# A change to a kernel

A Trainium2 kernel in raw Bass. Each change is traced through the code before it is run; then its result is given, and at the end why.

## The inputs

From the reference program:

~~~python
D_MODEL = 1024
BATCH = 1
SEQ = 512
DEPTH = 1
ROPE_THETA = 10000.0
NORM_EPS = 1e-6
GN_EPS = 1e-5
RET_HEADS = 4
RET_DK = 64
RET_DV = 128
RET_CHUNK = 128
NSA_HEADS = 8
NSA_KV_HEADS = 2
NSA_DK = 64
NSA_GROUP = NSA_HEADS // NSA_KV_HEADS
CMP_BLOCK = 32
CMP_STRIDE = 16
CMP_HID = 256
SLC_BLOCK = 64
SLC_TOPK = 16
SLC_LOCAL = 2
WINDOW = 512
NSA_QBLOCK = 128
SEL_BIG = 1e9
NEG = -1e30
D_RET = RET_HEADS * RET_DV
D_NSA = NSA_HEADS * NSA_DK
D_MIX = D_RET + D_NSA
RET_QK = RET_HEADS * RET_DK
NSA_KV = NSA_KV_HEADS * NSA_DK
NSA_GATES = 3 * NSA_HEADS
SPLITS = [RET_QK, RET_QK, D_RET, D_RET, D_NSA] + [NSA_KV] * 6 + [NSA_GATES]
IN_COLS = sum(SPLITS)
D_FF = 2816
CONV_WIDTH = 3
MIX_WIDTH = D_MODEL
HGRN_WIDTH = MIX_WIDTH // 2
CONV_WIDTH_2 = MIX_WIDTH - HGRN_WIDTH
HGRN_HEAD_DIM = 128
HGRN_HEADS = HGRN_WIDTH // HGRN_HEAD_DIM
CONV_GROUPS = 4
CONV_GROUP_DIM = CONV_WIDTH_2 // CONV_GROUPS
CONV_TAPS = 3
CHUNK = 64
IN_COLS_2 = 4 * HGRN_WIDTH + 3 * CONV_WIDTH_2
def setup_inputs(seed=0):
    out = dict(first_inputs(seed))
    for name, value in second_inputs(seed + 1).items():
        if name != "x":
            out[name + "_2"] = value
    return out
def setup_inputs(seed=0):
    import zlib
    import numpy as np
    out = dict(_drawn_inputs(seed))
    spreads = {}
    factors = {'ret_gn_w': 2.928,
     'cmp_k_pos': 44.85,
     'cmp_v_pos': 4.394,
     'norm_ffn_post': 3.514,
     'norm1_w_2': 6.204,
     'hgrn_onorm_w_2': 25.125,
     'conv_onorm_w_2': 64.0,
     'norm2_w_2': 22.139,
     'final_norm_w_2': 7.759}
    for name, (base, spread) in spreads.items():
        noise = np.random.default_rng([zlib.crc32(name.encode()), seed]).standard_normal(out[name].shape)
        drawn = base * np.exp(spread * noise) if base else spread * noise
        out[name] = __import__('jax').numpy.asarray(drawn.astype(out[name].dtype))
    for name, factor in factors.items():
        out[name] = (out[name] * factor).astype(out[name].dtype)
    return out
~~~

## The kernel

This version passes the check below. Parts that the changes do not touch are left out, as marked.

~~~python
from contextlib import ExitStack
import numpy as np
import concourse.bass as bass
from concourse import mybir
F32 = mybir.dt.float32
F32R = mybir.dt.float32r
U32 = mybir.dt.uint32
I32 = mybir.dt.int32
ACT = mybir.ActivationFunctionType
ALU = mybir.AluOpType
AX = mybir.AxisListType.X
P = 128
D = 1024
S = 512
NT = S // P
NK = D // P
# ... lines 17 to 19 left out
RQ, RK, RV, RG, NQ = 0, 256, 512, 1024, 1536
KCM, VCM, KSL, VSL, KWN, VWN, NG = 2048, 2176, 2304, 2432, 2560, 2688, 2816
IN_COLS = 2840
TAIL = IN_COLS - 5 * 512
RH, NH, GR = 4, 8, 2
DK = 64
# ... lines 26 to 41 left out
def constants():
# ... lines 43 to 53 left out
    cols["sin"] = s.reshape(NT, P, DK).transpose(1, 0, 2).reshape(P, -1)
# ... lines 55 to 69 left out
    decay = np.where(x >= 0, np.exp(np.log(gamma)[None, :, None] * np.maximum(x, 0)), 0.0) * DK ** -0.5
# ... lines 71 to 76 left out
CONST_COLS = [("ident", P), ("ones", P), ("cos", NT * DK), ("sin", NT * DK), ("ccos", DK), ("csin", DK),
# ... lines 78 to 86 left out
def build(nc, d):
    const_at, n_const = offsets(CONST_COLS)
    param_at, n_param = offsets(PARAM_COLS)
    with ExitStack() as ctx:
# ... lines 91 to 97 left out
        def sem(name):
            if name not in sems:
                sems[name] = ctx.enter_context(nc.semaphore(name))
            return sems[name]
# ... lines 102 to 105 left out
        HH, HL = HHr.bitcast(F32), HLr.bitcast(F32)
        RAW = sb("RAW", RING * CW)[:, :].rearrange("p (r n) -> p r n", r=RING)
# ... lines 108 to 113 left out
        A = sb("A", 22528)
        PS = ctx.enter_context(nc.psum_tensor("PS", [P, 8, 512], F32))
        def con(name):
            o, w = const_at[name]
            return CON[:, o:o + w]
# ... lines 119 to 121 left out
        used_misc = [0]
        def misc(n):
            used_misc[0] += n
            assert used_misc[0] <= 1024
            return MISC[:, used_misc[0] - n:used_misc[0]]
        ident = con("ident")
        sumsq, rstd = misc(4), misc(4)
# ... lines 129 to 135 stand in the diff
            after(eng, name)
        def after(eng, name):
            eng.wait_ge(sem("phase_ended"), 3 * (PHASE_ENDS.index(name) + 1))
        def link_for(eng, name):
            count = [0]
            def link(ins):
                count[0] += 1
                ins.then_inc(sem(name), 1)
                eng.wait_ge(sem(name), count[0])
# ... lines 145 to 155 left out
        def split_high(act, c, w=CW):
# ... lines 157 to 159 left out
            wait(act, "chunk_used", number(c, 1 - RING))
            nc.scalar.activation(WHr[:, slot(c), 0:w], RAW[:, slot(c), 0:w], ACT.Copy).then_inc(sem("high_done"), 1)
# ... lines 162 to 167 left out
        def mm3(out, L, R, first, last):
            nc.tensor.matmul(out, L[0], R[0], start=first, stop=False)
            nc.tensor.matmul(out, L[0], R[1], start=False, stop=False)
            return nc.tensor.matmul(out, L[1], R[0], start=False, stop=last)
# ... lines 172 to 174 left out
        def mm_t(pe, c, out, tag=None):
            pe.wait_ge(sem("low_done"), number(c, 1))
            wh = WHr[:, slot(c), :].rearrange("p (k n) -> p k n", k=NK)
            wl = WLr[:, slot(c), :].rearrange("p (k n) -> p k n", k=NK)
            for k in range(NK):
                tile_ready(pe, tag, k)
                last = mm3(out, (wh[:, k, :], wl[:, k, :]), (HHr[:, k, :], HLr[:, k, :]), k == 0, k == NK - 1)
            last.then_inc(sem("chunk_used"), 1)
        def mm_n2(pe, c, q, bank, w=512, tag=None):
            pe.wait_ge(sem("low_done"), number(c, 1))
            wh = WHr[:, slot(c), 0:2 * w].rearrange("p (k n) -> p k n", k=2)
            wl = WLr[:, slot(c), 0:2 * w].rearrange("p (k n) -> p k n", k=2)
            for kk in range(2):
                k = 2 * q + kk
                tile_ready(pe, tag, max(k, NT - 1))
                for t in range(NT):
                    ts = slice(t * P, (t + 1) * P)
                    last = mm3(PS[:, bank + t, 0:w], (HHr[:, k, ts], HLr[:, k, ts]), (wh[:, kk, :], wl[:, kk, :]),
                               k == 0, k == NK - 1)
            last.then_inc(sem("chunk_used"), 1)
        def mm_n1(pe, c, L, first, final):
            pe.wait_ge(sem("low_done"), number(c, 1))
            for t in range(NT):
                ts = slice(t * P, (t + 1) * P)
                for h in range(2):
                    hs = slice(h * 512, (h + 1) * 512)
                    last = mm3(PS[:, 2 * t + h, :], (L[0][:, ts], L[1][:, ts]),
# ... lines 202 to 210 left out
        def rms_act(act, link, src, tag, n=NT):
# ... lines 212 to 221 left out
        def rms_dve(dve, link, tag):
            dve.wait_ge(sem("rms_squares"), NORMS.index(tag) + 1)
            nc.vector.tensor_scalar(rstd, sumsq, 1.0 / D, EPS, ALU.mult, ALU.add).then_inc(sem("rms_mean"), 1)
            dve.wait_ge(sem("rms_root"), NORMS.index(tag) + 1)
            link(nc.vector.reciprocal(rstd, rstd))
        def turn_pe(pe, tag, src):
            for k in range(NK):
                for t in range(NT):
                    if k == 0 and src is XN:
                        pe.wait_ge(sem("rows_normed"), NT * ROWED.index(tag) + t + 1)
                    last = nc.tensor.transpose(PS[:, k, t * P:(t + 1) * P], src[:, t, k * P:(k + 1) * P], ident)
                last.then_inc(sem("tile_turned"), 1)
        def turn_dve(dve, link, tag, scale, bias=None, ready=None):
            for k in range(NK):
                n = NK * TURNS.index(tag) + k
                dve.wait_ge(sem("tile_turned"), n + 1)
                wait(dve, "tile_high", n - 1)
                sc = scale(k)
# ... lines 240 to 243 left out
                else:
                    ins = nc.vector.tensor_scalar(TMP[:, k % 2, :], PS[:, k, :], sc, bias(k), ALU.mult, ALU.add)
# ... lines 246 to 249 left out
        def turn_act(act, tag):
            for k in range(NK):
                act.wait_ge(sem("tile_scaled"), NK * TURNS.index(tag) + k + 1)
                nc.scalar.activation(HHr[:, k, :], TMP[:, k % 2, :], ACT.Copy).then_inc(sem("tile_high"), 1)
        def norm_turn(eng, who, tag, link=None, scale=None, bias=None):
# ... lines 255 to 257 left out
            elif who == "dve":
# ... lines 259 to 262 left out
                turn_dve(eng, link, tag, scale, bias)
# ... lines 264 to 267 left out
        def add_rows(eng, weigh):
            first = row_count[0]
            row_count[0] += NT
            for t in range(NT + 1):
                if t < NT:
                    weigh(t, XN[:, t, :].rearrange("p (a b) -> p a b", a=2)).then_inc(sem("rows_weighted"), 1)
                if t >= 1:
                    eng.wait_ge(sem("rows_weighted"), first + t)
                    nc.vector.tensor_tensor(X[:, t - 1, :], X[:, t - 1, :], XN[:, t - 1, :], ALU.add)\
# ... lines 277 to 279 left out
        def add_normed(eng, who, tag, link=None):
# ... lines 281 to 291 left out
        PJ = A[:, 0:NT * IN_COLS].rearrange("p (t n) -> p t n", t=NT)
        o1 = NT * IN_COLS
        Y = A[:, o1:o1 + 4096].rearrange("p (t n) -> p t n", t=NT)
        o2 = o1 + 4096
        R1 = over("HH", "HH_scratch", 0, 4096, F32)
        R2 = over("HL", "HL_scratch", 0, 4096, F32)
        RT = R1.rearrange("p (k t) -> p k t", k=8)
        QT = R2.rearrange("p (k t) -> p k t", k=8)
        KT = A[:, o2:o2 + 2048].rearrange("p (k t) -> p k t", k=4)
# ... lines 301 to 324 stand in the diff
        bn6, mv = misc(16 * 6), misc(32)
        DUP = R1[:, 0:2048].rearrange("p (w t g j x) -> p w t g j x", w=2, t=NT, g=2, j=2)
        BLK = R1[:, 2048:4096].rearrange("p (w k m) -> p w k m", w=2, k=16)
# ... lines 328 to 333 stand in the diff
        POS = W3[:, 4864:4896].rearrange("p (w k) -> p w k", w=2)
        KC = misc(192).rearrange("p (a n) -> p a n", a=3)
        KCT = misc(64)
        VBD = PJ[:, 0, RQ:RQ + 512].rearrange("p (g r n) -> p g r n", g=2, r=4)
        CT = [[PJ[:, 2 * w + g, RQ:RQ + 512] for g in range(2)] for w in range(2)]
        E4 = R1[:, 0:1024].rearrange("p (t h n) -> p t h n", t=NT, h=NH)
        PTC = R1[:, 1024:2048].rearrange("p (u t) -> p u t", u=8)
        mx4, z4 = misc(32), misc(32)
        gates = misc(NT * 24).rearrange("p (t g h) -> p t g h", t=NT, g=3)
        EX = W3[:, 0:1024].rearrange("p (r x) -> p r x", r=2)
        PT = W3[:, 1024:2048].rearrange("p (r x) -> p r x", r=2)
        OT = W3[:, 2048:3072].rearrange("p (r x) -> p r x", r=2)
# ... lines 346 to 357 left out
        MODROW = W3[:, 3072:4096]
# ... lines 359 to 389 left out
        STG = A[:, 0:16384].rearrange("p (r i t) -> p r i t", r=2, i=P)
# ... lines 391 to 398 left out
        X3 = R1.rearrange("p (t n) -> p t n", t=NT)
# ... lines 400 to 414 left out
        def _(sp):
            def load(c, src, w=CW):
                v = number(c, 1 - RING)
                wait(sp, "low_done", v)
                dst = RAW[:, slot(c), 0:w]
                if len(src.shape) == 3:
                    dst = dst.rearrange("p (a b) -> p a b", a=src.shape[1])
                sp.dma_start(dst, src).then_inc(sem(f"raw_landed{slot(c)}"), 16)
# ... lines 423 to 467 left out
        def _(pool):
# ... lines 469 to 480 left out
            for w in range(2):
                o = (KCM, VCM)[w]
                for t in range(NT):
                    src = PJ[:, t, o:o + 128].rearrange("p (g x) -> p g x", g=2).unsqueeze(2).to_broadcast([P, 2, 2, 64])
                    last = nc.gpsimd.tensor_copy(DUP[:, w, t], src)
# ... lines 486 to 489 left out
            for w in range(2):
                pool.wait_ge(sem("cmp_stored"), w + 1)
                for jj in range(2):
                    for g in range(2):
                        ps = slice(64 * jj, 64 * jj + 64)
                        for half in range(2):
                            src = CT[w][g][ps, :].rearrange("p (n k j) -> p k n j", k=8, j=2)[:, :, half:half + 31, jj]
                            last = nc.gpsimd.tensor_tensor(
                                BLK[ps, w, 8 * half:8 * half + 8, 32 * g:32 * g + 31], src,
                                POS[ps, w, 8 * half:8 * half + 8].unsqueeze(2).to_broadcast([64, 8, 31]), ALU.add)
# ... lines 500 to 508 left out
            def places_apart(t, i):
                pool.wait_ge(sem("eq_summed"), i + (4 * t + 1))
                p3 = PAB.rearrange("p s u -> p (s u)")[:, bass.ds(i * 64, 64)].rearrange("p (h k) -> p h k", k=TOPK).unsqueeze(3)
                it = con("iota")[:, 0:TOPK].unsqueeze(1).unsqueeze(1)
                nc.gpsimd.tensor_tensor(EQ, p3.to_broadcast([P, PH // 2, TOPK, TOPK]),
                                        it.to_broadcast([P, PH // 2, TOPK, TOPK]), ALU.subtract).then_inc(sem("eq_ready"), 1)
            def rows_apart(t, i, rs):
                for r in rs:
                    pool.wait_ge(sem("gm_ready"), i * 8 + (32 * t + 2 * r + 2))
                    rows = OHA[:, 8 * (r % 2):8 * (r % 2) + 8, :]
                    nums = LST[:, t % 2, 0, bass.ds(i * 32 + 8 * r, 8)].unsqueeze(2).to_broadcast([P, 8, P])
                    nc.gpsimd.tensor_tensor(rows, con("iota").unsqueeze(1).to_broadcast([P, 8, P]), nums,
# ... lines 521 to 543 left out
        def _(act):
# ... lines 545 to 551 left out
            for b in range(6):
                w = 512 if b < 5 else TAIL
                for q in range(4):
                    n = 4 * b + q + LEAD
                    split_high(act, (n, 0, 0), CW if n < 20 or n >= 24 else 2 * TAIL)
                act.wait_ge(sem("chunk_used"), 4 * b + 4)
# ... lines 558 to 572 stand in the diff
                    last = nc.scalar.activation(CT[w][g], PS[:, 2 * w + g, :], ACT.Copy)
                last.then_inc(sem("cmp_stored"), 1)
# ... lines 575 to 580 stand in the diff
            for w in range(2):
# ... lines 582 to 596 stand in the diff
                .then_inc(sem("ca_high"), 1)
            nc.scalar.activation(MASKr[:, 0, :], ident, ACT.Copy)
            nc.scalar.activation(MASKr[:, 1, :], con("causal"), ACT.Copy)
            act.wait_ge(sem("cmp_shifted"), 1)
            nc.scalar.activation(E4, E4, ACT.Exp).then_inc(sem("cmp_exp"), 1)
            act.wait_ge(sem("cmp_pt"), 1)
            for n in range(2):
                last = nc.scalar.activation(PTC[:, 4 * n:4 * n + 4, :], PS[:, 4 + n, :].rearrange("p (a b) -> p a b", a=4), ACT.Copy)
            last.then_inc(sem("cmp_pt_stored"), 1)
            barrier(act, "compressed attention")
            for s in range(len(units) + 1):
                if s < len(units):
# ... lines 609 to 611 left out
                    wait(act, "at_turned", s - 1)
# ... lines 613 to 615 left out
                if u >= 0 and u % 2 == 0:
                    w = (units[u][1] + 1) * P
                    act.wait_ge(sem("at_turned"), u + 1)
                    wait(act, "at_pv", u - 1)
                    nc.scalar.activation(PT[:, u % 2, 0:w], PS[:, 2 + u % 2, 0:w], ACT.Copy).then_inc(sem("at_stored0"), 1)
# ... lines 621 to 623 left out
                elif v in (0, 1, 3, 4) and k == NK:
                    act.wait_ge(sem("chunk_used"), FIRST["ada"] + NK * (v + 1))
                    wait(act, "mod_taken", v)
                    nc.scalar.activation(MODROW.rearrange("p (a b) -> p a b", a=2), PS[:, 6:8, :], ACT.Copy)\
                        .then_inc(sem("mod_row"), 1)
            barrier(act, "attention")
            turn_act(act, "mix")
            barrier(act, "turn")
# ... lines 632 to 635 left out
            nc.scalar.preload_act_table(ACT.Gelu_apprx_tanh)
            cu = FIRST["up"]
            with act.Fori(0, NF // 2) as i:
                for j in range(4):
# ... lines 640 to 642 left out
                    nc.scalar.activation(CV[:, j, :], PS[:, j, :], ACT.Copy,
                                         scale=ffc[:, i * 4 + j, 2:3]).then_inc(sem("up_tap"), 1)
                    if j % 2 == 1:
                        act.wait_ge(sem("up_conv"), i * 4 + j)
                        nc.scalar.activation(CV[:, j - 1, :], CV[:, j - 1, :], ACT.Gelu_apprx_tanh)\
                            .then_inc(sem("up_gelu"), 1)
            barrier(act, "up")
            for k in range(NF):
                if k == 0:
                    for m in range(3):
                        nc.scalar.activation(GSHr[:, m, :], GT[:, m, :], ACT.Copy).then_inc(sem("gt_high"), 1)
                c = FIRST["down"] + k
                split_high(act, (c + LEAD, 0, 0))
                if k + 3 < NF:
                    act.wait_ge(sem("chunk_used"), c)
                    nc.scalar.activation(GSHr[:, (k + 3) % 4, :], GT[:, k + 3, :], ACT.Copy)\
# ... lines 659 to 664 left out
            for m in range(24):
# ... lines 666 to 668 left out
                src = PS[:, m % 4, :]
                if kind == 0:
                    ins = nc.scalar.activation(HQ[:, n, :], src, ACT.Copy)
# ... lines 672 to 712 left out
            nc.scalar.activation(HHr[:, 4:8, :], CB, ACT.Copy).then_inc(sem("y2_high"), 1)
# ... lines 714 to 718 left out
            for m in range(17):
                if m < 16:
                    split_high(act, (c0 + m + LEAD, 0, 0))
                    act.wait_ge(sem("chunk_used"), c0 + m + 1)
                    wait(act, "keys_scored", m - 1)
                    nc.scalar.activation(QE[:, m % 2, :], PS[:, m % 4, :], ACT.Copy).then_inc(sem("query_stored"), 1)
                if m >= 1:
                    n = m - 1
                    act.wait_ge(sem("keys_scored"), n + 1)
                    nc.scalar.activation(SS[:, :, n, :], PS[:, 4 + n % 4, :].rearrange("p (t n) -> p t n", t=NT),
                                         ACT.Copy).then_inc(sem("scores_stored"), 1)
# ... lines 730 to 732 left out
            for s_ in range(NT + 2):
                for u in (2 * s_ - 4, 2 * s_ - 3):
                    if u < 0:
                        continue
                    def onehot(i, r):
# ... lines 738 to 741 left out
                        nc.scalar.activation(rows, rows, ACT.Relu, bias=1.0, scale=-1.0).then_inc(sem("rows_ready"), 1)
                    def store(i, qs):
                        for q in qs:
                            act.wait_ge(sem("gm_ready"), i * 4 + (16 * u + q + 5))
                            dst = STG[:, u % 2].rearrange("p i t -> p t i")[:, bass.ds(i * 16 + 4 * q, 4), :]
                            nc.scalar.activation(dst, PS[:, q, :].rearrange("p (t n) -> p t n", t=4), ACT.Copy)\
# ... lines 748 to 750 left out
                    wait(act, f"gates_written{u % 2}", 16 * (u // 2))
# ... lines 752 to 760 left out
                if 1 <= s_ <= NT:
                    act.wait_ge(sem("list_turned"), s_)
                    nc.scalar.activation(LST[:, (s_ - 1) % 2], PS[:, 4, 0:3 * P].rearrange("p (l t) -> p l t", l=3), ACT.Copy)\
# ... lines 764 to 774 left out
            def high(e, m, b):
                act.wait_ge(sem("w_done"), e + 3)
                nc.scalar.activation(WGTr[:, b, 0, m, :], WF[:, m % 2, :], ACT.Copy).then_inc(sem("w_high"), 1)
# ... lines 778 to 803 left out
        def _(dve):
            link = link_for(dve, "dve_step")
            for n in range(LEAD):
                split_low(dve, (n, 0, 0))
            dve.wait_ge(sem("param_landed"), 16)
            dve.wait_ge(sem("x_landed"), 16)
            norm_turn(dve, "dve", "pre1", link, lambda k: par("nmp", k, k + 1))
            for b in range(6):
# ... lines 812 to 820 stand in the diff
                w = S - j * P
                dve.wait_ge(sem("rt_scores"), u + 1)
                if j == 0:
                    wait(dve, "rt_out", h - 1)
                nc.vector.tensor_tensor(SR[:, h % 2, sr_at[j]:sr_at[j] + w], PS[:, u % 4, 0:w], DEC[:, h, 0:w],
                                        ALU.mult).then_inc(sem("rt_decayed"), 1)
            dve.wait_ge(sem("rt_out"), RH)
# ... lines 828 to 836 left out
            nc.vector.tensor_scalar(var, var, GN_EPS, None, ALU.add).then_inc(sem("gn_var"), 1)
            dve.wait_ge(sem("gn_root"), 1)
            link(nc.vector.reciprocal(var, var))
            for t in range(NT):
                for h in range(RH):
                    u = t * 4 + h
                    link(nc.vector.tensor_scalar(Y[:, t, h * P:(h + 1) * P], PS[:, 4 + t, h * P:(h + 1) * P],
                                                 mv[:, 2 * u:2 * u + 1], mv[:, 2 * u + 1:2 * u + 2],
                                                 ALU.subtract, ALU.mult))
                link(nc.vector.tensor_tensor(Y[:, t, 0:512], Y[:, t, 0:512], PJ[:, t, RG:RG + 512], ALU.mult))
            for w in range(2):
                dve.wait_ge(sem("blk_high"), w + 1)
                nc.vector.tensor_tensor(BLLr[:, w], BLK[:, w], BLH[:, w], ALU.subtract).then_inc(sem("blk_low"), 1)
# ... lines 850 to 855 stand in the diff
                    link(nc.vector.tensor_copy(KC[0:64, 0, :], src))
                    nc.vector.tensor_tensor(KC[0:64, 1, :], KC[0:64, 0, :], con("ccos")[0:64, :], ALU.mult)
                    nc.vector.tensor_tensor(KC[0:64, 2, 0:32], KC[0:64, 0, 32:64], con("csin")[0:64, 0:32], ALU.mult)
                    link(nc.vector.tensor_tensor(KC[0:64, 2, 32:64], KC[0:64, 0, 0:32], con("csin")[0:64, 32:64], ALU.mult))
                    nc.vector.tensor_tensor(KC[0:64, 0, :], KC[0:64, 1, :], KC[0:64, 2, :], ALU.add)\
                        .then_inc(sem("kc_roped"), 1)
                    dve.wait_ge(sem("kct_ready"), 1)
                    nc.vector.tensor_copy(KCT[0:64, :], PS[0:64, 5, 0:64]).then_inc(sem("kct_stored"), 1)
                else:
                    dve.wait_ge(sem("vc_ready"), 1)
                    for g in range(2):
                        last = nc.vector.tensor_tensor(
                            VBD[:, g], PS[:, 6 + g, 0:64].unsqueeze(1).to_broadcast([P, 4, 64]),
                            con("four").unsqueeze(2).to_broadcast([P, 4, 64]), ALU.mult)
                    link(last)
            barrier(dve, "compression")
            dve.wait_ge(sem("ca_high"), 1)
            nc.vector.tensor_tensor(CABr[:, 1], CA.unsqueeze(2).to_broadcast([P, NK, P]), CAB[:, 0], ALU.subtract)\
# ... lines 874 to 876 left out
            ok = con("cmp_ok").rearrange("p (t n) -> p t n", t=NT)
            no = con("cmp_no").rearrange("p (t n) -> p t n", t=NT)
            for t in range(NT):
                last = nc.vector.tensor_tensor(E4[:, t], sc[:, t], ok[:, t].unsqueeze(1).to_broadcast([P, NH, 32]), ALU.mult)
            link(last)
            for t in range(NT):
                last = nc.vector.tensor_tensor(E4[:, t], E4[:, t], no[:, t].unsqueeze(1).to_broadcast([P, NH, 32]), ALU.add)
# ... lines 884 to 886 left out
            nc.vector.tensor_tensor(E4f, E4f, mx4.unsqueeze(2).to_broadcast([P, 32, 32]), ALU.subtract)\
                .then_inc(sem("cmp_shifted"), 1)
            dve.wait_ge(sem("cmp_exp"), 1)
            for t in range(NT):
                last = nc.vector.tensor_tensor(E4[:, t], E4[:, t], ok[:, t].unsqueeze(1).to_broadcast([P, NH, 32]), ALU.mult)
            link(last)
            link(nc.vector.tensor_reduce(z4, E4f, AX, ALU.add))
            link(nc.vector.tensor_scalar(z4, z4, 1e-30, None, ALU.max))
            link(nc.vector.reciprocal(z4, z4))
            nc.vector.tensor_tensor(E4f, E4f, z4.unsqueeze(2).to_broadcast([P, 32, 32]), ALU.mult)\
                .then_inc(sem("cmp_probs"), 1)
            dve.wait_ge(sem("cmp_out"), 1)
            for t in range(NT):
                last = nc.vector.tensor_tensor(
                    Y[:, t, 512:1024].rearrange("p (h n) -> p h n", h=NH), PS[:, t, :].rearrange("p (h n) -> p h n", h=NH),
                    gates[:, t, 0, :].unsqueeze(2).to_broadcast([P, NH, DK]), ALU.mult)
            link(last)
            barrier(dve, "compressed attention")
            for s in range(len(units) + 2):
# ... lines 906 to 912 left out
                if 0 <= u < len(units) and u % 2 == 1:
                    w = (units[u][1] + 1) * P
                    dve.wait_ge(sem("at_turned"), u + 1)
                    wait(dve, "at_pv", u - 1)
# ... lines 917 to 921 left out
                elif v < 6 and k == NK and v % 3 == 2:
# ... lines 923 to 925 left out
                    nc.vector.tensor_tensor(g2, g2, PS[:, 6:8, :], ALU.add).then_inc(sem("mod_taken"), 1)
# ... lines 927 to 949 left out
            barrier(dve, "attention")
            turn_dve(dve, link, "mix", lambda k: par("gn", k, k + 1) if k < 4 else None)
            barrier(dve, "turn")
# ... lines 953 to 959 left out
            with dve.Fori(0, NF // 2) as i:
                for j in range(4):
                    split_low(dve, (cu + j + LEAD, i, 4))
                    dve.wait_ge(sem("up_tap"), i * 4 + (j + 1))
                    nc.vector.scalar_tensor_tensor(CV[:, j, 1:], PS[:, j, 0:S - 1], ffc[:, i * 4 + j, 1:2], CV[:, j, 1:],
                                                   ALU.mult, ALU.add).then_inc(sem("up_mid"), 1)
                    dve.wait_ge(sem("up_mid"), i * 4 + (j + 1))
                    nc.vector.scalar_tensor_tensor(CV[:, j, 2:], PS[:, j, 0:S - 2], ffc[:, i * 4 + j, 0:1], CV[:, j, 2:],
                                                   ALU.mult, ALU.add).then_inc(sem("up_conv"), 1)
# ... lines 969 to 1016 left out
            nc.vector.tensor_scalar(CC, PS[:, 0:4, :], 1.0 / P, EPS, ALU.mult, ALU.add).then_inc(sem("cv_mean"), 1)
# ... lines 1018 to 1042 left out
            for n, m in enumerate(LEVELS):
# ... lines 1044 to 1049 left out
                wait(dve, "lv_scores", 4 * n)
# ... lines 1051 to 1077 left out
            nc.vector.tensor_scalar(SC9, PS[:, 4:8, :], 1.0 / P, EPS, ALU.mult, ALU.add).then_inc(sem("o_mean"), 1)
# ... lines 1079 to 1124 left out
            def summed(t, i):
# ... lines 1126 to 1131 left out
                nc.vector.tensor_reduce(N12[:, t % 2].rearrange("p s u -> p (s u)")[:, bass.ds(i * 64, 64)],
                                        EQ.rearrange("p h k a -> p (h k) a"), AX, ALU.add).then_inc(sem("eq_summed"), 1)
# ... lines 1134 to 1142 left out
            for s_ in range(NT + 2):
                if s_ < NT:
                    wait(dve, "list_turned", s_ - 1)
                if s_ >= 2:
                    dve.wait_ge(sem("list_stored"), s_ - 1)
                def turn(i):
# ... lines 1149 to 1157 left out
                if s_ < NT:
                    for i in range(4):
                        turn(i)
                else:
                    with dve.Fori(0, 4) as i:
                        turn(i)
                if 1 <= s_ <= NT:
# ... lines 1165 to 1167 left out
                    link(nc.vector.tensor_reduce(zg, BV[:, t % 2], AX, ALU.add))
                    link(nc.vector.reciprocal(zg, zg))
                    nc.vector.tensor_tensor(BV[:, t % 2], BV[:, t % 2], zg.unsqueeze(2).to_broadcast([P, PH, TOPK]),
                                            ALU.mult).then_inc(sem("list_ready"), 1)
                if s_ < NT:
                    link(nc.vector.tensor_copy(zs8, BV[:, s_ % 2, :, 0]))
                    nc.vector.tensor_tensor(BV[:, s_ % 2], BV[:, s_ % 2], zs8.unsqueeze(2).to_broadcast([P, PH, TOPK]),
# ... lines 1175 to 1186 left out
            def step(c, g8, b, u, v):
                n = 0
                for half in range(2):
# ... lines 1190 to 1201 left out
                    if v:
# ... lines 1203 to 1206 left out
                        for t in range(NT):
                            acc = YA[:, t, half * 512:(half + 1) * 512]
                            last = nc.vector.tensor_tensor(acc, acc, PS[:, t, :], ALU.add)
# ... lines 1210 to 1215 left out
            for t in range(NT):
                dve.wait_ge(sem("rows_weighted"), 3 * NT + t + 1)
                nc.vector.tensor_tensor(X[:, t, :], YA[:, t, :], X3[:, t, :], ALU.add).then_inc(sem("rows_added"), 1)
# ... lines 1219 to 1225 left out
        def _(pe):
            pe.wait_ge(sem("const_landed"), 16)
            norm_turn(pe, "pe", "pre1")
            for b in range(6):
                w = 512 if b < 5 else TAIL
                wait(pe, "proj_stored", b - 1)
# ... lines 1232 to 1245 stand in the diff
                    for j in range(t + 1):
                        o = sr_at[j] + (t - j) * P
                        last = nc.tensor.matmul(PS[:, 4 + t, h * P:(h + 1) * P], SR[:, h % 2, o:o + P],
                                                PJ[:, j, RV + h * P:RV + (h + 1) * P], start=(j == 0), stop=(j == t))
                last.then_inc(sem("rt_out"), 1)
            for h in range(RH):
                for j in range(NT):
                    u = 4 * h + j
                    wait(pe, "rt_decayed", u - 3)
                    nc.tensor.matmul(PS[:, u % 4, 0:S - j * P], RT[0:64, 4 + h, j * P:(j + 1) * P],
                                     RT[0:64, h, j * P:S], start=True, stop=True).then_inc(sem("rt_scores"), 1)
                if h >= 1:
                    rt_out(h - 1)
            rt_out(RH - 1)
            for w in range(2):
                pe.wait_ge(sem("cmp_dup"), w + 1)
                for g in range(2):
                    for t in range(NT):
# ... lines 1264 to 1269 stand in the diff
                    c = (FIRST["cmp"] + 4 * w + q, 0, 0)
                    pe.wait_ge(sem("low_done"), number(c, 1))
                    wh = WHr[:, slot(c), :].rearrange("p (k n) -> p k n", k=4)
# ... lines 1273 to 1295 stand in the diff
                    g = h // 4
                    last = nc.tensor.matmul(PS[:, t, 32 * h:32 * h + 32], QT[0:64, h, t * P:(t + 1) * P],
                                            KCT[0:64, 32 * g:32 * g + 32], start=True, stop=True)
            last.then_inc(sem("cs_ready"), 1)
            pe.wait_ge(sem("cmp_probs"), 1)
            for t in range(NT):
                for g in range(2):
                    u = 2 * t + g
                    last = nc.tensor.transpose(PS[:, 4 + u // 4, (u % 4) * P:(u % 4 + 1) * P],
                                               E4[:, t, 4 * g:4 * g + 4, :].rearrange("p h n -> p (h n)"), ident)
# ... lines 1306 to 1312 left out
            barrier(pe, "compressed attention")
            pe.wait_ge(sem("ca_low"), 1)
            for s in range(len(units) + 2):
                if s < len(units):
                    b, t, h = units[s]
                    wait(pe, "at_exp", s - 1)
                    nc.tensor.matmul(PS[:, s % 2, 0:(t + 1) * P], QT[0:64, h, t * P:(t + 1) * P],
                                     KT[0:64, 2 * b + h // 4, 0:(t + 1) * P], start=True, stop=False)
# ... lines 1321 to 1323 left out
                if v < 6 and k < NK:
                    if k == 0:
                        wait(pe, "mod_taken", v)
                    c = (FIRST["ada"] + NK * v + k, 0, 0)
                    pe.wait_ge(sem("low_done"), number(c, 1))
                    for half in range(2):
                        hs = slice(half * 512, (half + 1) * 512)
                        last = mm3(PS[:, 6 + half, :], (CABr[:, 0, k, :], CABr[:, 1, k, :]),
                                   (WHr[:, slot(c), hs], WLr[:, slot(c), hs]), k == 0, k == NK - 1)
                    last.then_inc(sem("chunk_used"), 1)
                elif v < 6 and k == NK + 1 and v % 3 < 2:
                    pe.wait_ge(sem("mod_row"), v - v // 3 + 1)
                    for n in range(NK):
                        last = nc.tensor.matmul(PS[:, 6, n:n + 1], MODROW[:, n * P:(n + 1) * P], ident[:, 0:1],
# ... lines 1338 to 1340 left out
                if 0 <= u < len(units):
# ... lines 1342 to 1346 left out
                    for j in range(t + 1):
                        last = nc.tensor.transpose(PS[:, 2 + u % 2, j * P:(j + 1) * P], EX[:, u % 2, j * P:(j + 1) * P], ident)
                    last.then_inc(sem("at_turned"), 1)
                u = s - 2
                if u >= 0:
# ... lines 1352 to 1354 left out
                    if h == 0:
                        wait(pe, "at_taken", n - 1)
                    o = (VSL, VWN)[b] + 64 * (h // 4)
                    for j in range(t + 1):
                        last = nc.tensor.matmul(PS[:, 4 + n % 2, h * DK:(h + 1) * DK], PT[:, u % 2, j * P:(j + 1) * P],
                                                PJ[:, j, o:o + DK], start=(j == 0), stop=(j == t))
                    last.then_inc(sem("at_pv"), 1)
            barrier(pe, "attention")
            turn_pe(pe, "mix", Y)
            barrier(pe, "turn")
# ... lines 1365 to 1383 left out
            for m in range(24):
                wait(pe, "p2_stored", m - 3)
# ... lines 1386 to 1394 left out
            for n in range(8):
# ... lines 1396 to 1398 left out
                for h in range(4):
                    wait(pe, "lv_taken", 4 * (n - 2) + h + 1)
# ... lines 1401 to 1418 left out
            for c in range(4):
                wait(pe, "state_ready", c)
# ... lines 1421 to 1436 left out
            for m in range(17):
                if m < 16:
                    wait(pe, "query_stored", m - 3)
                    mm_t(pe, (c0 + m, 0, 0), PS[:, m % 4, :], "pre4" if m == 0 else None)
                if m >= 1:
                    n = m - 1
                    pe.wait_ge(sem("query_stored"), n + 1)
                    wait(pe, "scores_stored", n - 3)
# ... lines 1445 to 1450 left out
            for s_ in range(1, NT + 2):
# ... lines 1452 to 1463 left out
                if s_ <= NT:
                    t = s_ - 1
                    pe.wait_ge(sem("list_ready"), t + 1)
                    wait(pe, "list_stored", t)
# ... lines 1468 to 1554 left out
~~~

## The check

Each version is built for the chip and then run in the instruction-level simulator with its race detector on. The run must end, and the outputs must be finite and agree with the reference within bounds. A version can fail by a data race, a semaphore race, a deadlock, NaN or inf, wrong values, a read of memory that it has not written, or a refusal by the build. The simulator fills memory that was never written with NaN and refuses most reads of bytes that still belong to an earlier tile.

## Change 1, to the kernel above

~~~diff
--- before.py
+++ after.py
@@ -129,7 +129,7 @@
         def wait(eng, s, v):
             if not (isinstance(v, int) and v <= 0):
                 eng.wait_ge(sem(s), v)
-        PHASE_ENDS = ["projection", "rope", "compression", "compressed attention", "attention", "turn",
+        PHASE_ENDS = ["projection", "compression", "compressed attention", "attention", "turn",
                       "up", "win2", "convolution", "levels", "states", "queries", "gates", "experts"]
         def barrier(eng, name):
             eng.drain().then_inc(sem("phase_ended"), 1)
@@ -301,24 +301,29 @@
         o3 = o2 + 2048
         W3 = A[:, o3:22528]
         assert 22528 - o3 >= 4608
+        def head_bank(n):
+            return n if n < 8 else 2 + n % 2
         ROPED = [(RQ + 64 * h) for h in range(8)] + [NQ + 64 * h for h in range(8)] + \
                 [KSL, KSL + 64, KWN, KWN + 64]
-        def bc(ap, shape):
-            return ap.to_broadcast(shape)
-        def rope_dve(link):
-            for t in range(NT):
-                for o, n in ((RQ, 8), (NQ, 8), (KSL, 2), (KWN, 2)):
-                    src = PJ[:, t, o:o + n * DK].rearrange("p (h x) -> p h x", x=DK)
-                    c = con("cos")[:, t * DK:(t + 1) * DK].unsqueeze(1).to_broadcast([P, n, DK])
-                    s = con("sin")[:, t * DK:(t + 1) * DK].unsqueeze(1)
-                    a = R1[:, 0:n * DK].rearrange("p (h x) -> p h x", x=DK)
-                    b = R2[:, 0:n * DK].rearrange("p (h x) -> p h x", x=DK)
-                    nc.vector.tensor_tensor(a, src, c, ALU.mult)
-                    nc.vector.tensor_tensor(b[:, :, 0:32], src[:, :, 32:64],
-                                            s[:, :, 0:32].to_broadcast([P, n, 32]), ALU.mult)
-                    link(nc.vector.tensor_tensor(b[:, :, 32:64], src[:, :, 0:32],
-                                                 s[:, :, 32:64].to_broadcast([P, n, 32]), ALU.mult))
-                    link(nc.vector.tensor_tensor(src, a, b, ALU.add))
+        def rope(link, o, n):
+            for t in range(NT):
+                src = PJ[:, t, o:o + n * DK].rearrange("p (h x) -> p h x", x=DK)
+                c = con("cos")[:, t * DK:(t + 1) * DK].unsqueeze(1).to_broadcast([P, n, DK])
+                s = con("sin")[:, t * DK:(t + 1) * DK].unsqueeze(1)
+                a = W3[:, 2048:2048 + n * DK].rearrange("p (h x) -> p h x", x=DK)
+                b = W3[:, 2560:2560 + n * DK].rearrange("p (h x) -> p h x", x=DK)
+                nc.vector.tensor_tensor(a, src, c, ALU.mult)
+                nc.vector.tensor_tensor(b[:, :, 0:32], src[:, :, 32:64], s[:, :, 0:32].to_broadcast([P, n, 32]), ALU.mult)
+                link(nc.vector.tensor_tensor(b[:, :, 32:64], src[:, :, 0:32],
+                                             s[:, :, 32:64].to_broadcast([P, n, 32]), ALU.mult))
+                last = nc.vector.tensor_tensor(src, a, b, ALU.add)
+                if t < NT - 1:
+                    link(last)
+            last.then_inc(sem("roped"), 1)
+            dve_roped[0] += 1
+            nc.vector.wait_ge(sem("roped"), dve_roped[0])
+        dve_roped = [0]
+        ROPES = {0: (RQ, 8), 3: (NQ, 8), 4: (KSL, 2), 5: (KWN, 2)}
         DEC = W3[:, 0:2048].rearrange("p (h x) -> p h x", h=RH)
         SR = W3[:, 2048:2048 + 2 * 1280].rearrange("p (r x) -> p r x", r=2)
         sr_at = [0, 512, 896, 1152]
@@ -328,6 +333,7 @@
         BLHr = over("A", "BLH", o3, 2048, F32R).rearrange("p (w k m) -> p w k m", w=2, k=16)
         BLLr = over("A", "BLL", o3 + 2048, 2048, F32R).rearrange("p (w k m) -> p w k m", w=2, k=16)
         BLH = BLHr.bitcast(F32)
+        HT = DUP.rearrange("p w t g j x -> p (w t g j x)")[:, 0:512].rearrange("p (w n) -> p w n", w=2)
         HID = W3[:, 4096:4608].rearrange("p (f g r n) -> p f g r n", f=2, g=2, r=4)
         HIDK = misc(128).rearrange("p (f m) -> p f m", f=2)
         W2 = W3[:, 4608:4864].rearrange("p (w f n) -> p w f n", w=2, f=2)
@@ -558,15 +564,17 @@
                 for t in range(NT):
                     last = nc.scalar.activation(PJ[:, t, b * 512:b * 512 + w], PS[:, 4 * (b % 2) + t, 0:w], ACT.Copy)
                 last.then_inc(sem("proj_stored"), 1)
+                if b == 3:
+                    nc.scalar.activation(PJ[:, :, RG:RG + 512], PJ[:, :, RG:RG + 512], ACT.Silu)
             barrier(act, "projection")
             nc.scalar.activation(gates.rearrange("p t g h -> p t (g h)"), PJ[:, :, NG:NG + 24], ACT.Sigmoid)
-            link(nc.scalar.activation(PJ[:, :, RG:RG + 512], PJ[:, :, RG:RG + 512], ACT.Silu))
-            barrier(act, "rope")
-            for n in range(20):
-                act.wait_ge(sem("head_turned"), n + 1)
-                dst = RT[0:64, n, :] if n < 8 else QT[0:64, n - 8, :] if n < 16 else KT[0:64, n - 16, :]
-                nc.scalar.activation(dst, PS[0:64, n % 8, :], ACT.Copy,
-                                     scale=DK ** -0.5 if 8 <= n < 16 else 1.0).then_inc(sem("head_stored"), 1)
+            def store_heads(ns):
+                for n in ns:
+                    act.wait_ge(sem("head_turned"), n + 1)
+                    dst = RT[0:64, n, :] if n < 8 else QT[0:64, n - 8, :] if n < 16 else KT[0:64, n - 16, :]
+                    nc.scalar.activation(dst, PS[0:64, head_bank(n), :], ACT.Copy,
+                                         scale=DK ** -0.5 if 8 <= n < 16 else 1.0).then_inc(sem("head_stored"), 1)
+            store_heads(range(8))
             for w in range(2):
                 act.wait_ge(sem("cmp_turned"), w + 1)
                 for g in range(2):
@@ -575,6 +583,7 @@
             act.wait_ge(sem("gn_var"), 1)
             nc.scalar.activation(mv.rearrange("p (u s) -> p u s", s=2)[:, :, 1], mv.rearrange("p (u s) -> p u s", s=2)[:, :, 1],
                                  ACT.Sqrt).then_inc(sem("gn_root"), 1)
+            store_heads(range(8, 20))
             for w in range(2):
                 act.wait_ge(sem("blk_ready"), w + 1)
                 nc.scalar.activation(BLHr[:, w], BLK[:, w], ACT.Copy).then_inc(sem("blk_high"), 1)
@@ -582,15 +591,7 @@
                 for q in range(4):
                     split_high(act, (FIRST["cmp"] + 4 * w + q + LEAD, 0, 0))
                 act.wait_ge(sem("chunk_used"), FIRST["cmp"] + 4 * w + 4)
-                for f in range(2):
-                    for g in range(2):
-                        src = PS[:, 2 * w + f, 32 * g:32 * g + 32]
-                        if w == 0:
-                            last = nc.scalar.activation(HIDK[:, f, 32 * g:32 * g + 32], src, ACT.Gelu_apprx_tanh)
-                        else:
-                            last = nc.scalar.activation(HID[:, f, g], src.unsqueeze(1).to_broadcast([P, 4, 32]),
-                                                        ACT.Gelu_apprx_tanh)
-                last.then_inc(sem("hid_gelu"), 1)
+                nc.scalar.activation(HT[0:64, w, :], PS[0:64, w, 0:256], ACT.Gelu_apprx_tanh).then_inc(sem("hid_gelu"), 1)
             barrier(act, "compression")
             link(nc.scalar.activation(CA, par("c"), ACT.Silu))
             nc.scalar.activation(CABr[:, 0], CA.unsqueeze(2).to_broadcast([P, NK, P]), ACT.Copy)\
@@ -812,9 +813,11 @@
                 for q in range(4):
                     n = 4 * b + q + LEAD
                     split_low(dve, (n, 0, 0), CW if n < 20 or n >= 24 else 2 * TAIL)
+                if b - 1 in ROPES:
+                    dve.wait_ge(sem("proj_stored"), b)
+                    rope(link, *ROPES[b - 1])
             barrier(dve, "projection")
-            rope_dve(link)
-            barrier(dve, "rope")
+            rope(link, *ROPES[5])
             dve.wait_ge(sem("decay_landed"), 16)
             for u in range(4 * RH):
                 h, j = u // 4, u % 4
@@ -850,6 +853,15 @@
             for q in range(8):
                 split_low(dve, (FIRST["cmp"] + q + LEAD, 0, 0))
             for w in range(2):
+                dve.wait_ge(sem("hid_turned"), w + 1)
+                for f in range(2):
+                    if w == 0:
+                        last = nc.vector.tensor_copy(HIDK[:, f, :], PS[:, 2, 64 * f:64 * f + 64])
+                    for g in range(2):
+                        if w == 1:
+                            src = PS[:, 3, 64 * f + 32 * g:64 * f + 32 * g + 32]
+                            last = nc.vector.tensor_copy(HID[:, f, g], src.unsqueeze(1).to_broadcast([P, 4, 32]))
+                last.then_inc(sem("hid_stored"), 1)
                 if w == 0:
                     dve.wait_ge(sem("kc_ready"), 1)
                     src = PS[0:64, 4, 0:64]
@@ -1232,14 +1244,17 @@
                 for q in range(4):
                     mm_n2(pe, (4 * b + q, 0, 0), q, 4 * (b % 2), w, "pre1" if b == 0 else None)
             barrier(pe, "projection")
-            barrier(pe, "rope")
-            for n in range(20):
-                wait(pe, "head_stored", n - 7)
-                o = ROPED[n]
-                for t in range(NT):
-                    last = nc.tensor.transpose(PS[0:64, n % 8, t * P:(t + 1) * P], PJ[:, t, o:o + DK], ident)
-                last.then_inc(sem("head_turned"), 1)
-            pe.wait_ge(sem("head_stored"), 20)
+            def turn_heads(ns):
+                for n in ns:
+                    wait(pe, "head_stored", n - 7 if n < 8 else n - 1)
+                    o = ROPED[n]
+                    if n >= 18:
+                        pe.wait_ge(sem("roped"), len(ROPES))
+                    for t in range(NT):
+                        last = nc.tensor.transpose(PS[0:64, head_bank(n), t * P:(t + 1) * P], PJ[:, t, o:o + DK], ident)
+                    last.then_inc(sem("head_turned"), 1)
+            turn_heads(range(8))
+            pe.wait_ge(sem("head_stored"), 8)
             def rt_out(h):
                 pe.wait_ge(sem("rt_decayed"), 4 * h + 4)
                 for t in range(NT):
@@ -1264,6 +1279,8 @@
                         last = nc.tensor.transpose(PS[:, 2 * w + g, t * P:(t + 1) * P],
                                                    DUP[:, w, t, g].rearrange("p j x -> p (j x)"), ident)
                 last.then_inc(sem("cmp_turned"), 1)
+            pe.wait_ge(sem("cmp_stored"), 2)
+            turn_heads(range(8, 20))
             for w in range(2):
                 pe.wait_ge(sem("blk_low"), w + 1)
                 for q in range(4):
@@ -1273,23 +1290,28 @@
                     wl = WLr[:, slot(c), :].rearrange("p (k n) -> p k n", k=4)
                     for kk in range(4):
                         k = 4 * q + kk
-                        for f in range(2):
-                            fs = slice(f * P, (f + 1) * P)
-                            last = mm3(PS[:, 2 * w + f, 0:64], (wh[:, kk, fs], wl[:, kk, fs]),
-                                       (BLHr[:, w, k, :], BLLr[:, w, k, :]), k == 0, k == 15)
+                        last = mm3(PS[0:64, w, 0:256], (BLHr[:, w, k, :], BLLr[:, w, k, :]),
+                                   (wh[:, kk, :], wl[:, kk, :]), k == 0, k == 15)
                     last.then_inc(sem("chunk_used"), 1)
-            pe.wait_ge(sem("hid_gelu"), 1)
+            pe.wait_ge(sem("head_stored"), 20)
+            for w in range(2):
+                pe.wait_ge(sem("hid_gelu"), w + 1)
+                for f in range(2):
+                    last = nc.tensor.transpose(PS[:, 2 + w, 64 * f:64 * f + 64], HT[0:64, w, f * P:(f + 1) * P],
+                                               ident[0:64, 0:64])
+                last.then_inc(sem("hid_turned"), 1)
+            pe.wait_ge(sem("hid_stored"), 1)
             for f in range(2):
                 last = nc.tensor.matmul(PS[0:64, 4, 0:64], HIDK[:, f, :], W2[:, 0, f, :], start=(f == 0), stop=(f == 1))
             last.then_inc(sem("kc_ready"), 1)
-            pe.wait_ge(sem("hid_gelu"), 2)
+            pe.wait_ge(sem("kc_roped"), 1)
+            nc.tensor.transpose(PS[0:64, 5, 0:64], KC[0:64, 0, :], ident[0:64, 0:64]).then_inc(sem("kct_ready"), 1)
+            pe.wait_ge(sem("hid_stored"), 2)
             for g in range(2):
                 for f in range(2):
                     last = nc.tensor.matmul(PS[:, 6 + g, 0:64], HID[:, f, g].rearrange("p r n -> p (r n)"), W2[:, 1, f, :],
                                             start=(f == 0), stop=(f == 1))
             last.then_inc(sem("vc_ready"), 1)
-            pe.wait_ge(sem("kc_roped"), 1)
-            nc.tensor.transpose(PS[0:64, 5, 0:64], KC[0:64, 0, :], ident[0:64, 0:64]).then_inc(sem("kct_ready"), 1)
             barrier(pe, "compression")
             for t in range(NT):
                 for h in range(NH):
~~~

### Trace

1. The diff in order.
 - PHASE_ENDS loses "rope".
 - `rope_dve` becomes `rope(link, o, n)` with scratch in W3[2048:3072], semaphore `roped` and table ROPES. `head_bank` is added.
 - HT is laid over DUP, R1[0:512].
 - ACT: Silu moves into `b == 3`; `store_heads` is split 0..7 and 8..19; one Gelu per w goes into HT.
 - DVE: ropes run inside the projection loop; `hid_turned` leads to copies into HIDK/HID and `hid_stored`.
 - PE: `turn_heads` is split; the compression matmul writes PS[0:64, w, 0:256]; there are HT transposes to banks 2 and 3; the kct transpose moves before the vc matmuls.

2. Phases. `after` waits for 3*(index+1). ACT, DVE and PE each lose exactly one `barrier(.., "rope")`, so the counts stay consistent. Any `after` call in the left-out SP and Pool lines is not visible.

3. Rope columns and order. At b=1 DVE waits `proj_stored` 1 and ropes 0:512, which is block 0. At b=4 it waits 4 and ropes 1536:2048, block 3. At b=5 it waits 5 and ropes 2304:2432, inside block 4. After the barrier comes 2560:2688, block 5. Each wait covers the ACT stores of that block.
 Could DVE hang there? `proj_stored` b needs `chunk_used` 4b, which needs `low_done` 4b. DVE has already split through chunk 4b+3+LEAD. No cycle.

4. Constants. DVE now reads cos and sin before any phase barrier; only `pe.wait_ge(sem("const_landed"), 16)` is printed. `proj_stored` comes from ACT after `chunk_used`, from PE after that wait, so the load is ordered through the chain.

5. Rope scratch. The base o3 is 11360+4096+2048 = 17504, and W3 has 5024 columns. The scratch 2048:3072 avoids HH and HL, which PE still reads. DEC is W3[0:2048], W2 starts at 4608 and POS at 4864. SR shares 2048:3072, but DVE writes SR after `nc.vector.wait_ge(sem("roped"), ...)`. Between t trips, `link(last)` separates the reads of a and b from the next writes; on t=3 the `roped` increment and wait do it. The counts run 1, 2, 3, 4.

6. Silu at b=3 reads PJ[1024:1536], written by ACT at b=2. Formerly a drained barrier stood between. The Trainium skill's VectorE page warns that a same-engine read after write needs a semaphore, and reports a ScalarE accumulator case read stale. Is there one here?
 ACT at b=3 has waited `chunk_used` 16. Chunk 15 needs its low half, hence its high half. `split_high` of chunk 15 is issued at 4b+q+LEAD = 15. For LEAD of 3 or less that falls in b=3, after the b=2 stores.
 LEAD is left out. RING bounds it, since DVE splits LEAD chunks before the norm lets PE use any. A, X, HH and HL already hold about 22528+4096*3 = 34816 columns. With MISC 1024, RING=4 at 3*4096 would reach 48128 columns, below about 208 KiB, leaving room for the constants. So these sizes allow RING=4, and LEAD of 3 or less is only likely.
 ACT is strict FIFO, so `high_done` of chunk 15 implies the b=2 stores ended. The loop ACT → DVE → PE → ACT orders Silu.

7. Heads 0..7. Banks 0..7 were emptied before the projection barrier. PE waits are n-7, at most 0, so none are needed. RT is in HH, free after that barrier. `pe.wait_ge(sem("head_stored"), 8)` precedes the scores, which use banks 0..3, and outputs in 4..7. RQ was roped at b=1, ahead of the barrier.

8. Heads 8..19. `pe.wait_ge(sem("cmp_stored"), 2)` says ACT has read banks 0..3. Head 8 goes to bank 2, 9 to bank 3, 10 to bank 2 with `head_stored` 9, which says head 8 is stored. Head 19 goes to bank 3 with 18, so head 17 is stored. Heads 18 and 19 wait `roped` 4; heads 8..17 were roped before the barrier. CT overwrites only RQ and RK columns, so NQ, KSL and KWN survive. DVE reads banks 4..7 meanwhile, which are separate banks.
 Does ACT reach the stores? It waits `cmp_turned` 2, then `gn_var`. DVE reaches `gn_var` after `rt_out`, with no need of heads 8..19. PE's cmp transposes precede heads 8..19. No cycle on the printed waits. QT and KT are next read after the compression barrier.

9. Compression matmul. lhsT BLHr[:, w, k, :] is [128,64], rhs wh[:, kk, :] is [128,256], out is [64,256] in bank w. That is legal in size: 1 KiB of one bank. The three products match the old pairing with operands exchanged. Banks 0 and 1 were read by ACT before `cmp_stored` 2. Banks 2 and 3, still read for heads, are not touched.

10. HT. DUP's last reader is PE's transpose, counted by `cmp_turned` 2, which ACT waited for. BLK is R1[2048:4096], disjoint. ACT writes all of HT[0:64, w] after the eight-chunk counts. PE waits `hid_gelu` w+1 and `head_stored` 20 before writing banks 2 and 3. The transpose takes [64,128] with ident[0:64,0:64] to [128,64], columns 64f. Column 32g+n agrees with HIDK's old layout and with the HID source slices.

11. The handshake. DVE w=0: `hid_turned` 1, two copies, `hid_stored` 1, then `kc_ready`. PE sends kc to bank 4. DVE ropes it and signals `kc_roped`; PE transposes to bank 5, signals `kct_ready`; DVE stores. DVE w=1: `hid_turned` 2, four copies, `hid_stored` 2; PE runs vc. The moved kct block is what makes this order finish: DVE needs `kct_ready` before it can give `hid_stored` 2.
 While DVE reads bank 2, PE writes bank 3: no collision. Banks 4..7 were read by DVE before `hid_stored`, and PE waits for that. HID, W3[4096:4608], covers the tail of SR, whose reads ended at `rt_out` 4.

12. Operand legality. DVE copies from PSUM have one PSUM input and fp32 SBUF outputs; broadcasting the source only steps by zero. GpSimd receives no new PSUM operand. Gelu on 64 partitions reads one bank. No MISC columns are added, and HT takes no new space.

13. Gates and Silu results. Gates are written after the projection barrier and read by DVE after later barriers; the RG gate product comes after ACT's projection drain. KWN rope and gates touch disjoint columns.

14. Weighing. The riskiest new access is Silu's read of block 2 on ACT; `act.wait_ge(sem("chunk_used"), 16)` closes it through chunk 15's high half. Next is the reuse of banks 2 and 3, closed by `cmp_stored` 2, the n-1 counts and `head_stored` 20. What remains is Pool's and SP's unseen waits. No fault follows from the printed lines, so a pass is forecast.

Verdict before the run: it passes the check (chance of passing: 82 in 100).

### Result

The version passed the check.

## Why change 1 passed

A near version deadlocked:

~~~text
DeadlockException: Deadlock detected!
simulate(): machine quiescent with 38 timeline(s) still parked — deadlock:
  core 0 I-1363: parked on SemWait { wait: SyncWait { sync_type: semaphore, id: 110, ant_name: Some("phase_ended"), wait_mode: sem_ge_imm, wait_value: Some(6), wait_reg: None }, receive_overhead_ns: 8 }
  core 0 I-15403: parked on SemWait { wait: SyncWait { sync_type: semaphore, id: 104, ant_name: Some("low_done"), wait_mode: sem_ge_reg, wait_value: None, wait_reg: Some("SP_tmp_184") }, receive_overhead_ns: 0 }
[cut]
~~~

From that version to this one:

~~~diff
--- before.py
+++ after.py
@@ -1305,4 +1305,6 @@
                 last = nc.tensor.matmul(PS[0:64, 4, 0:64], HIDK[:, f, :], W2[:, 0, f, :], start=(f == 0), stop=(f == 1))
             last.then_inc(sem("kc_ready"), 1)
+            pe.wait_ge(sem("kc_roped"), 1)
+            nc.tensor.transpose(PS[0:64, 5, 0:64], KC[0:64, 0, :], ident[0:64, 0:64]).then_inc(sem("kct_ready"), 1)
             pe.wait_ge(sem("hid_stored"), 2)
             for g in range(2):
@@ -1311,6 +1313,4 @@
                                             start=(f == 0), stop=(f == 1))
             last.then_inc(sem("vc_ready"), 1)
-            pe.wait_ge(sem("kc_roped"), 1)
-            nc.tensor.transpose(PS[0:64, 5, 0:64], KC[0:64, 0, :], ident[0:64, 0:64]).then_inc(sem("kct_ready"), 1)
             barrier(pe, "compression")
             for t in range(NT):
~~~

The place that could most easily have broken is the handshake between PE and DVE in the compression phase. In the DVE loop over `w`, the trip w=0 waits at `dve.wait_ge(sem("kct_ready"), 1)` before its last copy, into KCT. Only the trip w=1 raises `hid_stored` to 2. PE therefore has to give `kct_ready` before it waits for `hid_stored` 2. This version does so: the `kc_roped` wait and the KC transpose stand before `pe.wait_ge(sem("hid_stored"), 2)`.

The near version had them after the vc matmuls. PE then waited for `hid_stored` 2, while DVE waited for `kct_ready`, which PE had not reached: a cycle of two engines.

The printed part of the message names neither of those two waits. Its `phase_ended` wait for 6 is 3*(1+1), the "compression" entry of PHASE_ENDS, which cannot be met while PE and DVE have not reached that barrier. Its `low_done` wait uses a register named `SP_tmp_184` and is likely a stalled weight load. Both look like victims. The lines that differ fix the cause.

The deciding rule comes from the code: each engine runs its waits in program order, so no wait may stand ahead of the increment that its own release needs.

The trace in hindsight. Step 11 decided it: "The moved kct block is what makes this order finish". That is the near version's fault exactly, though step 14 ranks Silu and banks 2 and 3 as riskier.

Step 10 is false in "after the eight-chunk counts": the wait is `FIRST["cmp"] + 4 * w + 4`, so w=0 follows four chunks and only w=1 follows eight. Its conclusion stands, since `cmp_turned` 2 already freed DUP.

Step 6 rests on the left-out LEAD, RING and buffer sizes. Step 14 leaves the waits of Pool and SP open. The pass settles these for the simulator's ordering and race checks, not for the chip.

To carry over. When one stage of a two-pass loop moves to another engine, list each engine's waits and increments in program order over both passes, and check that no engine waits for a signal that this engine's loop gives in its second pass before giving a signal that the same loop needs in its first pass.
